# A change to a kernel

A Trainium2 kernel in Tile for eight cores. Each change is traced through the code before it is run; then its result is given, and at the end why.

## The inputs

From the reference program:

~~~python
D_MODEL = 1024
BATCH = 1
SEQ = 512
DEPTH = 1
ATTN_HEADS = 8
ATTN_HEAD_DIM = 64
ATTN_WIDTH = ATTN_HEADS * ATTN_HEAD_DIM
DILATED_PATTERNS = ((128, 1), (512, 4), (2048, 16))
ATTN_BLOCK = 128
DN_HEADS = 4
DN_HEAD_DIM = 128
DN_WIDTH = DN_HEADS * DN_HEAD_DIM
DN_CHUNK = 64
CONV_WIDTH = 4
MIX_WIDTH = ATTN_WIDTH + DN_WIDTH
IN_SECTIONS = (ATTN_WIDTH, ATTN_WIDTH, ATTN_WIDTH, DN_WIDTH, DN_WIDTH, DN_WIDTH, DN_HEADS, DN_HEADS, DN_WIDTH)
IN_COLS = sum(IN_SECTIONS)
D_FF = 2816
NORM_EPS = 1e-6
L2_EPS = 1e-6
INIT_NOISE = 0.02
kernel_name = "hybrid_dilated_attn_gated_deltanet_macaron"
_drawn_inputs = setup_float32
def setup_float32(seed: int = 0) -> dict:
    key = jax.random.key(0)
    ks = jax.random.split(key, 17)
    f32 = jnp.float32
    L = DEPTH
    def normal(k, shape, scale):
        return jax.random.normal(k, shape, f32) * scale
    def gain(k, shape):
        return 1.0 + INIT_NOISE * jax.random.normal(k, shape, f32)
    dt = jnp.exp(jax.random.uniform(ks[9], (L, DN_HEADS), f32, float(np.log(1e-3)), float(np.log(1e-1))))
    return {
        "x": normal(ks[0], (BATCH, SEQ, D_MODEL), 1.0),
        "norm_ffn1": gain(ks[1], (L, D_MODEL)),
        "ffn1_gate": normal(ks[2], (L, D_MODEL, D_FF), D_MODEL ** -0.5),
        "ffn1_up": normal(ks[3], (L, D_MODEL, D_FF), D_MODEL ** -0.5),
        "ffn1_down": normal(ks[4], (L, D_FF, D_MODEL), D_FF ** -0.5),
        "norm_mix": gain(ks[5], (L, D_MODEL)),
        "w_in": normal(ks[6], (L, D_MODEL, IN_COLS), D_MODEL ** -0.5),
        "conv_w": normal(ks[7], (L, CONV_WIDTH, 3 * DN_WIDTH), CONV_WIDTH ** -0.5),
        "a_log": jnp.log(jax.random.uniform(ks[8], (L, DN_HEADS), f32, 1.0, 16.0)),
        "dt_bias": dt + jnp.log(-jnp.expm1(-dt)),
        "dn_norm": gain(ks[10], (L, DN_HEAD_DIM)),
        "w_out": normal(ks[11], (L, MIX_WIDTH, D_MODEL), MIX_WIDTH ** -0.5),
        "norm_ffn2": gain(ks[12], (L, D_MODEL)),
        "ffn2_gate": normal(ks[13], (L, D_MODEL, D_FF), D_MODEL ** -0.5),
        "ffn2_up": normal(ks[14], (L, D_MODEL, D_FF), D_MODEL ** -0.5),
        "ffn2_down": normal(ks[15], (L, D_FF, D_MODEL), D_FF ** -0.5),
        "norm_final": gain(ks[16], (D_MODEL,)),
    }
def setup_float32(seed=0):
    import zlib
    import numpy as np
    out = dict(_drawn_inputs(seed))
    spreads = {}
    factors = {'norm_ffn1': 5.484,
     'norm_mix': 3.799,
     'dn_norm': 6.454,
     'norm_ffn2': 7.997,
     'norm_final': 2.861}
    for name, (base, spread) in spreads.items():
        noise = np.random.default_rng([zlib.crc32(name.encode()), seed]).standard_normal(out[name].shape)
        drawn = base * np.exp(spread * noise) if base else spread * noise
        out[name] = jnp.asarray(drawn.astype(out[name].dtype))
    for name, factor in factors.items():
        out[name] = (out[name] * factor).astype(out[name].dtype)
    return out
def setup_inputs():
    return {k: jnp.asarray(v).astype(jnp.bfloat16) for k, v in setup_float32(0).items()}
~~~

## The kernel

This version passes the check below. Parts that the changes do not touch are left out, as marked.

~~~python
import heapq
import numpy as np
import ml_dtypes
from concourse import mybir, bass
BF = mybir.dt.bfloat16
F32 = mybir.dt.float32
A = mybir.AluOpType
AF = mybir.ActivationFunctionType
ET = mybir.EngineType
ALL = ("core_a", "core_b", "hbm")
G = [list(range(8))]
HT = 256
TO = 32
EPS = 1e-6
FW = (128, 128, 96)
# ... lines 16 to 24 left out
def _const_bf16():
    i = np.arange(128)
# ... lines 27 to 29 left out
    mats = [
        (p == f),
        np.ones((128, 128)),
        np.full((128, 128), 1.0 / 1024),
# ... lines 34 to 40 stand in the diff
    i = np.arange(128)
    p, f = i[:, None], i[None, :]
    return np.stack([np.asarray(m, np.float32) for m in ((p <= f), (p > f), np.ones((128, 128)))], 1)
def _const_taps():
    t = np.zeros((4, 64), np.float32)
    t[3] = 1.0
    return t.astype(ml_dtypes.bfloat16)
def _const_bias():
    p = np.arange(128)[:, None]
    col = np.arange(512)[None, :]
    d = p + 384 - col
    c = ((d >= 0) & (d <= 128)).astype(np.float64)
    c += (d >= 0) & (d % 4 == 0)
    c += (d >= 0) & (d % 16 == 0)
    out = np.full((8, 128, 512), -1e30, np.float32)
    for h in range(8):
        slope = 2.0 ** (-(h + 1))
# ... lines 58 to 75 stand in the diff
        self.n += 1
        heapq.heappush(self.heap, (t, self.n, pri, gen, val))
    def set(self, name, t):
        self.ev[name] = t
        for pri, gen, t0 in self.wait.pop(name, []):
            self.push(max(t, t0), pri, gen, None)
    def rel(self):
        self.relc += 1
# ... lines 84 to 86 left out
    def grant(self):
        self.bwait.sort(key=lambda w: (w[0], w[1]))
        for w in list(self.bwait):
            if self.banks > w[3]:
                self.banks -= 1
                self.bwait.remove(w)
                self.push(max(self.now, w[1]), w[0], w[2], None)
    def advance(self, t, pri, gen, val, eng):
        self.now, self.log, self.relc = t, [], 0
        try:
            y = gen.send(val)
        except StopIteration:
            y = StopIteration
# ... lines 100 to 105 stand in the diff
        for _ in range(self.relc):
# ... lines 107 to 113 stand in the diff
            for e in es:
                self.q[e].append((pri, t + (hop if e != eng else 0.06), self.n, gen, tok, y == ANY))
        elif isinstance(y, (int, float)):
            self.push(t + y, pri, gen, None)
        elif isinstance(y, str):
            self.set(y, t + hop)
            self.push(t + hop, pri, gen, None)
        elif y[0] == "w":
            if y[1] in self.ev:
                self.push(max(t + hop, self.ev[y[1]]), pri, gen, None)
            else:
                self.wait.setdefault(y[1], []).append((pri, gen, t + hop))
        else:
            self.bwait.append((pri, t + hop, gen, y[1]))
# ... lines 128 to 132 left out
    def run(self):
        while True:
            best = None
            for e, q in self.q.items():
                q[:] = [w for w in q if not w[4][0]]
                if q:
                    st = max(self.free[e], min(w[1] for w in q))
                    if best is None or st < best[0]:
                        best = (st, e)
            if self.heap and (best is None or self.heap[0][0] <= best[0]):
                t, _, pri, gen, val = heapq.heappop(self.heap)
                self.now = t
                if gen is None:
                    self.freed()
                else:
                    self.advance(t, pri, gen, val, None)
                continue
# ... lines 150 to 156 stand in the diff
class Eng:
    def __init__(self, flow, key, eng):
        self._f, self._k, self._e = flow, key, eng
    def __getattr__(self, nm):
        fn = getattr(self._e, nm)
        def call(*a, **k):
            o = k.get("out", a[0] if a else None)
# ... lines 164 to 176 stand in the diff
def kernel(tc, ins, outs):
    nc = tc.nc
    out = outs[0]
    x = ins["x"][0]
    w_in = ins["w_in"][0]
    cb_d = nc.inline_tensor(_const_bf16(), "cst_bf")
    cf_d = nc.inline_tensor(_const_f32(), "cst_f32")
# ... lines 184 to 190 stand in the diff
        K = es.enter_context(tc.sbuf_pool(name="work", bufs=2))
        PS = es.enter_context(tc.psum_pool(name="ps", bufs=2))
        def wt(shape, name, dt=BF, tag=None):
            return W.tile(shape, dt, name=name, tag=tag or name)
        def kt(shape, name, dt=BF, bufs=None):
            if bufs is None:
                return K.tile(shape, dt, name=name, tag=name)
            return K.tile(shape, dt, name=name, tag=name, bufs=bufs)
        nc.scalar.preload_act_table_set("natural_log_exp_and_others")
        xn = wt([128, 4, 1024], "xn")
# ... lines 201 to 213 stand in the diff
        def load_gu(n, eng):
            for k in ("gate", "up"):
                t = wt([128, 8, 352], f"ffn{n}_{k}_sb", tag=f"ffn_{k}")
                src = ins[f"ffn{n}_{k}"][0].rearrange("(c p) f -> p c f", p=128)
                ffw[n, k] = (t, src)
        def dma_gu(n, eng):
            for k in ("gate", "up"):
                t, src = ffw[n, k]
# ... lines 222 to 226 left out
        def dma_dn(n, eng):
            t = ffw[n, "down"][0]
            src = ins[f"ffn{n}_down"][0]
# ... lines 230 to 241 left out
        for hh in range(2):
            nc.sync.dma_start(out=xo[32 * hh:32 * hh + 32, :], in_=x[bass.ds(pid * 32 + 256 * hh, 32), :])
        nc.sync.dma_start(out=cb[:], in_=cb_d[:, :, :])
        ident = idt[:]
        ones1 = cb[:, 1, :]
        onesD = cb[:, 2, :]
        NM = [cb[:, 3 + k, :] for k in range(3)]
        Mc = cb[:, 6, :]
        Ut = cf[:, 0, :]
# ... lines 251 to 254 left out
        def wcols(name, parts):
# ... lines 256 to 258 left out
            for off, n in parts:
                nc.sync.dma_start(out=t[:, :, o:o + n],
                                  in_=w_in[:, bass.ds(off, n)].rearrange("(c p) f -> p c f", p=128),
# ... lines 262 to 264 left out
        w_k = wcols("w_k", [(2048 + 128 * hd, 128)])
        w_n = wcols("w_n", [(1024 + 64 * pid, 64), (3072 + hd, 1), (3076 + hd, 1)])
        w_q = wcols("w_q", [(1536 + 128 * hd, 128)])
# ... lines 268 to 274 stand in the diff
        nc.sync.dma_start(out=smb[4:8, :], in_=cwd[:, bass.ds(128 * hd, 128)], allow_slow_non_contiguous=True)
# ... lines 276 to 281 stand in the diff
        bias = wt([128, 512], "bias", F32)
# ... lines 283 to 291 stand in the diff
        x1 = [wt([128, 8, TO], f"x1_{i}", F32) for i in range(2)]
        x2 = [wt([128, 8, TO], f"x2_{i}", F32) for i in range(2)]
        h1s = [wt([128, 8, TO], f"h1s_{i}") for i in range(2)]
        h2s = [wt([128, 8, TO], f"h2s_{i}") for i in range(2)]
        hT = [wt([128, 8, HT], f"hT_{i}") for i in range(2)]
        h2T = [wt([128, 8, HT], f"h2T_{i}") for i in range(2)]
        ys = [wt([128, 8, 8, TO], f"ys_{i}") for i in range(2)]
        yr = [wt([128, 8, HT], f"yr_{i}") for i in range(2)]
        ms = [wt([128, 8, 2, TO], f"ms_{i}") for i in range(2)]
        mr = [wt([128, 8, 2, TO], f"mr_{i}") for i in range(2)]
        on = [wt([128, HT], f"on_{i}") for i in range(2)]
        raw = wt([128, 3, 515], "raw")
# ... lines 304 to 329 stand in the diff
            nc.vector.memset(ffw[2, "down"][0][0:1, 1:3, 0:1], 0.0)
            dma_gu(2, nc.sync)
            dma_dn(2, nc.sync)
        def f2(t):
            return t[:].rearrange("p s c t -> p s (c t)")
        def a2a(dst, src):
            with tc.collective(replica_groups=G, shared_outs=[dst], sems=1) as cc:
                (recv,) = cc.sems
                inc = cc.remote_dma_broadcast_einops(dst, src, remote_sem=recv, rearrange="R p S f -> S p R f")
                cc.wait_inc(recv, inc, acquire=[dst])
        def ag(dst, src, pat="R p f -> S p R f"):
            with tc.collective(replica_groups=G, shared_outs=[dst], sems=1) as cc:
                (recv,) = cc.sems
                inc = cc.remote_dma_broadcast_einops(dst, src, remote_sem=recv, repeat=pat)
                cc.wait_inc(recv, inc, acquire=[dst])
        BIG, SMALL = 2.25, 1.2
        def bank(shape, dt=F32, res=0):
            yield ("ps", res)
            return PS.tile(shape, dt, name="p", tag="p", bufs=8)
        def copy(e, dst, src):
            if e == DVE:
                V.tensor_copy(dst, src)
# ... lines 352 to 362 stand in the diff
            ss = kt([128, 1], "x_ss", F32)
            junk = kt([128, 1024], "x_junk")
            yield eng
            if eng == ACT:
                AC.activation(junk[:], xn[:, a, :], AF.Square, accum_out=ss[:])
            else:
                V.scalar_tensor_tensor(junk[:], xn[:, a, :], 1.0, xn[:, a, :], A.mult, A.mult, accum_out=ss[:])
# ... lines 370 to 374 left out
            V.tensor_scalar(xs[:], xn[:, a, :], ss[:], None, A.mult)
            yield ("w", "gains")
            for h in range(2):
                ps = yield from bank([128, 4, 128], BF)
                yield PE
                for c in range(4):
# ... lines 381 to 390 stand in the diff
                    AC.mul(dst[:, c, :], ps[:, c, :], gv[:, c:c + 1])
            F.rel()
            yield f"xT{a}{h}"
        def s_xown():
            ps = yield from bank([128, 8, 64], BF)
            yield PE
            for c in range(8):
                T.transpose(ps[:, c, :], xo[:, 128 * c:128 * c + 128], ident[0:64, 0:64])
# ... lines 399 to 407 stand in the diff
            F.rel()
            yield ACT
            AC.activation(naexp[:], sc_f[:, 0:1], AF.Exp)
            yield DVE
            V.tensor_scalar(naexp[:], naexp[:], -1.0, None, A.mult)
# ... lines 413 to 418 left out
        def silu_steps(dst, src, pdim, cols, nm, rel=True):
# ... lines 420 to 441 left out
        def s_ffn(n, hh, hx, wait, ysend, pri):
            for w in wait:
                yield ("w", w)
            wg, wu = ffw[n, "gate"][0], ffw[n, "up"][0]
            hid = kt([128, 3, HT], "hid")
            F.spawn(s_down(n, hh, hid, ysend, pri), pri)
            for m in range(3):
                gw = FW[m]
                ps = yield from bank([128, 2, HT], res=2)
                for k, w in enumerate((wg, wu)):
                    for dc in range(8):
                        if dc % 2 == 0:
                            yield PE
                        T.matmul(ps[:gw, k, :], w[:, dc, 128 * m:128 * m + gw], hx(dc), start=dc == 0, stop=dc == 7)
                F.spawn(s_ffgate(n, hh, m, ps, hid), pri)
# ... lines 457 to 511 stand in the diff
            yield DVE
            V.scalar_tensor_tensor(x1[hh][:], ps[:], 0.5, xoT[:, :, 32 * hh:32 * hh + 32], A.mult, A.add)
            F.rel()
            yield from rnorm_steps(x1[hh][:], g_mix, h1s[hh][:], f"xg1{hh}")
            ag(hT[hh][:].rearrange("p c (r t) -> p c r t", t=TO), h1s[hh][:], "R p c t -> S p c R t")
            yield BIG
            yield f"hT{hh}"
        def s_mixer(hh):
            yield ("w", f"hT{hh}")
            hv = hT[hh]
            p0 = 3 * hh
            def proj(w):
                ps = yield from bank([128, HT])
                for dc in range(8):
                    if dc % 2 == 0:
# ... lines 527 to 532 stand in the diff
            for a in range(2):
                for dc in range(8):
                    if dc % 4 == 0:
                        yield PE
                    T.matmul(psn[:, a, :], hv[:, dc, 128 * a:128 * a + 128], w_n[:, dc, :], start=dc == 0, stop=dc == 7)
            F.spawn(s_decay(hh, psn), 1 + p0)
            ps = yield from proj(w_q)
            F.spawn(s_kq(hh, 1, ps), 2 + p0)
            ps = yield from proj(w_vg)
# ... lines 542 to 549 stand in the diff
            nm = "kq"[i]
            e = yield ANY
            copy(e, raw[:, i, 3 + t0:3 + t0 + HT], ps[:])
            F.rel()
            yield ("w", "consts")
            psc = yield from bank([128, HT])
            yield PE
            for j in range(4):
                T.matmul(psc[:], diag[:, i, j, :], raw[:, i, t0 + j:t0 + j + HT], start=j == 0, stop=j == 3)
# ... lines 559 to 565 stand in the diff
            rr = kt([128, HT], nm + "_r", F32)
            yield ACT
            AC.activation(rr[:], pss[:], AF.Ln, bias=epst[:])
            F.rel()
            yield ACT
            AC.activation(rr[:], rr[:], AF.Exp, scale=-0.5)
            kn = kt([128, HT], nm + "_n")
# ... lines 573 to 577 left out
            sv[hh, nm] = kn
            yield f"{nm}n{hh}"
            yield ("w", f"bec{hh}")
            psq = yield from bank([128, 2, 128])
            yield PE
            for c in range(2):
                T.matmul(psq[:, c, :], sv[hh, "k"][:, 128 * c:128 * c + 128], kn[:, 128 * c:128 * c + 128], start=True, stop=True)
            if i == 0:
# ... lines 586 to 609 stand in the diff
                        V.tensor_scalar(kd[:, c, :], psa[:, c, :], be[:, c, 127:128], None, A.mult)
                    else:
                        AC.mul(kd[:, c, :], psa[:, c, :], be[:, c, 127:128])
                F.rel()
                sv[hh, "kd"] = kd
                yield f"kd{hh}"
            else:
                at = kt([128, 2, 128], "at")
                yield DVE
                V.tensor_tensor(at[:], psq[:], sv[hh, "BEc"][:], A.mult)
# ... lines 620 to 631 stand in the diff
            V.tensor_scalar(Z[:, :, 0], psn[:, :, 64], -1.0, None, A.mult)
            V.tensor_scalar(Z[:, :, 1], psn[:, :, 65], sc_f[:, 1:2], None, A.add)
            za = kt([128, 2, 2], "za", F32)
            V.scalar_tensor_tensor(za[:], Z[:], -1.0, Z[:], A.mult, A.max)
            yield ACT
            AC.activation(za[:], za[:], AF.Exp, scale=-1.0)
            AC.activation(za[:], za[:], AF.Ln, bias=1.0)
            yield DVE
            sp = kt([128, 2, 2], "sp", F32)
            V.scalar_tensor_tensor(sp[:], Z[:], 0.0, za[:], A.max, A.add)
            graw = kt([128, 2], "graw", F32)
            V.tensor_scalar(graw[:], sp[:, :, 1], naexp[:], None, A.mult)
# ... lines 644 to 696 stand in the diff
                e = yield ANY
                copy(e, dst, src)
                F.rel()
            pa = yield from bank([128, 128], BF)
            yield PE
            T.transpose(pa[:], O[0], ident)
# ... lines 703 to 718 left out
            for l in (0, 1, 2):
# ... lines 720 to 722 left out
                pb = yield from bank([128, 2, 128])
# ... lines 724 to 727 left out
                XY = kt([128, 2, 128], f"XY{c}")
                yield from evac(XY[:, 0:n, :], pb[:, 0:n, :])
# ... lines 730 to 737 stand in the diff
                T.matmul(pb[:, 1, :], O[l + 1], Y, start=True, stop=True)
                PP = kt([128, 2, 128], f"PP{c}")
                yield from evac(PP[:], pb[:])
                pb = yield from bank([128, 2, 128])
                yield PE
                T.matmul(pb[:, 0, :], ident, X, start=True, stop=False)
                T.matmul(pb[:, 0, :], PP[:, 1, :], X, start=False, stop=True)
                T.matmul(pb[:, 1, :], ident, ident, start=True, stop=False)
# ... lines 746 to 748 left out
        def s_vg(hh, ps):
            t0 = HT * hh
# ... lines 751 to 776 left out
        def s_chain(hh):
# ... lines 778 to 781 left out
            vn, kn, qe, at, kd = sv[hh, "vn"], sv[hh, "k"], sv[hh, "qe"], sv[hh, "at"], sv[hh, "kd"]
            neg, EG = sv[hh, "neg"], sv[hh, "EG"]
            for c in range(2):
                S = St[0]
# ... lines 786 to 826 left out
        def s_out(hh, c, pso):
# ... lines 828 to 834 left out
            dst = ms[hh][0:64, 4 * c:4 * c + 4, 0, :]
# ... lines 836 to 841 left out
        def s_aqk(hh, ps):
            t0 = HT * hh
# ... lines 844 to 850 left out
        def s_attn(hh, a):
# ... lines 852 to 858 left out
            nm = kt([128, 1], "a_nm", F32)
# ... lines 860 to 886 left out
            V.tensor_tensor(ms[hh][64:128, 4 * a:4 * a + 4, 0, :], pav[64:128].rearrange("p (s t) -> p s t", t=TO), dn[64:128].rearrange("p (s t) -> p s t", t=TO), A.mult)
            F.rel()
            yield f"a_o{hh}{a}"
        def s_wout(hh):
            for c in range(2):
                yield ("w", f"o{hh}{c}")
                yield ("w", f"a_o{hh}{c}")
# ... lines 894 to 900 stand in the diff
            V.tensor_tensor(ss[:], pr[:, :, 0, :], pr[:, :, 1, :], A.add)
            yield ACT
            AC.activation(ss[:], ss[:], AF.Ln, bias=epst[0:64, :], scale=1.0 / 128)
# ... lines 904 to 919 stand in the diff
            yield from rnorm_steps(x2[hh][:], g_ffn2, h2s[hh][:], f"xg2{hh}")
            ag(h2T[hh][:].rearrange("p c (r t) -> p c r t", t=TO), h2s[hh][:], "R p c t -> S p c R t")
            yield BIG
# ... lines 923 to 975 stand in the diff
~~~

## The check

Each version is built for the chip and then run in the instruction-level simulator with its race detector on. The run must end, and the outputs must be finite and agree with the reference within bounds. A version can fail by a data race, a semaphore race, a deadlock, NaN or inf, wrong values, a read of memory that it has not written, or a refusal by the build. The simulator fills memory that was never written with NaN and refuses most reads of bytes that still belong to an earlier tile. Tile gives a tile its slot at its first write; tiles of one tag take their slots in the order in which the code first writes them, while other ready work may be reordered; a deadlock over slots is found when the kernel is built.

## Change 1, to the kernel above

~~~diff
--- before.py
+++ after.py
@@ -34,7 +34,7 @@
         -1.0 * ((p < f) & blk(8)),
         -1.0 * ((p < f) & blk(32) & ~blk(8)),
         -1.0 * ((p < f) & ~blk(32)),
-        (p <= f),
+        np.where(p > f, -1e30, 0.0),
     ]
     return np.stack([np.asarray(m, np.float32) for m in mats], 1).astype(ml_dtypes.bfloat16)
 def _const_f32():
@@ -58,18 +58,19 @@
         b = -slope * d + np.log(np.maximum(c, 1e-9))
         out[h] = np.where(c > 0, b, -1e30)
     return out
-PE, ACT, DVE, ANY = "pe", "act", "dve", "any"
+PE, ACT, DVE, POOL, ANY = "pe", "act", "dve", "pool", "any"
 class Flow:
-    HOP = {PE: 0.19, ACT: 0.13, DVE: 0.13, None: 0.0}
+    HOP = {PE: 0.19, ACT: 0.13, DVE: 0.13, POOL: 0.13, None: 0.0}
     def __init__(self):
         self.n = 0
         self.ev, self.wait = {}, {}
-        self.free = {PE: 0.0, ACT: 0.0, DVE: 0.0}
-        self.q = {PE: [], ACT: [], DVE: []}
+        self.free = {PE: 0.0, ACT: 0.0, DVE: 0.0, POOL: 0.0}
+        self.q = {PE: [], ACT: [], DVE: [], POOL: []}
         self.heap = []
         self.banks, self.bwait = 8, []
         self.log, self.relc = [], 0
         self.now = 0.0
+        self.cold = 0.0
     def spawn(self, gen, pri, at=None):
         self.push(self.now if at is None else at, pri, gen, None)
     def push(self, t, pri, gen, val):
@@ -100,6 +101,11 @@
         c = sum(x for _, x in self.log)
         assert all(e == eng for e, _ in self.log), (eng, self.log)
         if eng:
+            if eng == PE:
+                if t - self.free[PE] > 2.0:
+                    self.cold = t + 3.0
+                if t < self.cold:
+                    c *= 1.6
             t = t + c
             self.free[eng] = t
         hop = self.HOP[eng]
@@ -107,7 +113,7 @@
             self.push(t + 0.1, -1, None, None)
         if y is StopIteration:
             return
-        if y in (PE, ACT, DVE, ANY):
+        if y in (PE, ACT, DVE, POOL, ANY):
             es = (ACT, DVE) if y == ANY else (y,)
             tok = [False]
             self.n += 1
@@ -150,7 +156,7 @@
             if best is None:
                 break
             st, e = best
-            w = min((w for w in self.q[e] if w[1] <= st + 0.04), key=lambda w: w[:3])
+            w = min((w for w in self.q[e]), key=lambda w: (max(0.0, w[1] - st) + 0.08 * w[0], w[2]))
             w[4][0] = True
             self.advance(max(st, w[1]), w[0], w[3], e if w[5] else None, e)
         assert not self.wait and not self.bwait, (list(self.wait), len(self.bwait))
@@ -164,13 +170,23 @@
             n = 1
             for d in o.shape[1:]:
                 n *= d
-            f32 = any(getattr(x, "dtype", None) == F32 for x in a)
+            big = [x for x in (*a, *k.values()) if isinstance(x, bass.AP) and (n == 1 or x.free_size() > 1)]
+            sc = sum(isinstance(x, bass.AP) for x in (*a, *k.values())) - len(big) if n > 1 else 0
+            f32 = any(x.dtype == F32 for x in big)
+            ps = any("PS" in str(x.space).upper() for x in big)
             if self._k == PE:
-                c = max(0.027, n * 0.00047) * (4 if a[1].dtype == F32 else 1)
+                c = max(0.027, n * 0.00051) * (4 if a[1].dtype == F32 else 1)
             elif self._k == DVE:
-                c = 0.066 + n * (0.00104 if f32 else 0.00052) + (0.5 if "accum_out" in k else 0)
+                if nm in ("tensor_copy", "tensor_scalar"):
+                    r = 1.04 if f32 else 0.52
+                    r = r if ps else r / 2
+                else:
+                    r = 1.04 if f32 or "accum_out" in k else 0.52
+                c = 0.066 + n * r * 0.001 + 0.06 * sc
+            elif self._k == POOL:
+                c = 0.1 + n * 0.00205
             else:
-                c = 0.07 + n * 0.00082
+                c = 0.05 + n * 0.00082 + (0 if ps else 0.045) + 0.09 * sc
             self._f.log.append((self._k, c))
             return fn(*a, **k)
         return call
@@ -184,7 +200,7 @@
     tp_d = nc.inline_tensor(_const_taps(), "cst_taps")
     bias_d = nc.inline_tensor(_const_bias(), "cst_bias")
     F = Flow()
-    V, AC, T, _ = Eng(F, "dve", nc.vector), Eng(F, "act", nc.scalar), Eng(F, "pe", nc.tensor), None
+    V, AC, T, GP = Eng(F, "dve", nc.vector), Eng(F, "act", nc.scalar), Eng(F, "pe", nc.tensor), Eng(F, "pool", nc.gpsimd)
     from contextlib import ExitStack
     with ExitStack() as es:
         W = es.enter_context(tc.sbuf_pool(name="w", bufs=1))
@@ -201,13 +217,14 @@
         cb = wt([128, 7, 128], "cb")
         cf = wt([128, 3, 128], "cf", F32)
         xr = x.rearrange("(a p) d -> p a d", p=128)
-        gn = wt([32, 128], "gn")
+        gn = wt([8, 128], "gn")
         idt = wt([128, 128], "idt")
         nc.scalar.dma_start(out=idt[:], in_=cb_d[:, 0, :])
-        for i, nm in enumerate(("norm_ffn1", "norm_mix", "norm_ffn2", "norm_final")):
+        def gain_rows(nm):
             src = ins[nm]
             src = src[0] if len(src.shape) == 2 else src[:]
-            nc.scalar.dma_start(out=gn[8 * i:8 * i + 8, :], in_=src.rearrange("(c p) -> c p", p=128))
+            return src.rearrange("(c p) -> c p", p=128)
+        nc.scalar.dma_start(out=gn[:], in_=gain_rows("norm_ffn1"))
         for a in range(2):
             nc.sync.dma_start(out=xn[:, a, :], in_=xr[:, a, :])
         ffw = {}
@@ -268,7 +285,7 @@
         w_vg = wcols("w_vg", [(2560 + 64 * pid, 64), (3080 + 64 * pid, 64)])
         w_a = wcols("w_a", [(64 * pid, 64), (512 + 64 * pid, 64)])
         nc.sync.dma_start(out=cf[:], in_=cf_d[:, :, :])
-        smb = wt([33, 128], "smb")
+        smb = wt([88, 128], "smb")
         nc.vector.memset(smb[:], 0.0)
         cwd = ins["conv_w"][0]
         nc.sync.dma_start(out=smb[0:4, :], in_=cwd[:, bass.ds(512 + 128 * hd, 128)], allow_slow_non_contiguous=True)
@@ -276,6 +293,8 @@
         nc.sync.dma_start(out=smb[8:12, 0:64], in_=cwd[:, bass.ds(1024 + 64 * pid, 64)], allow_slow_non_contiguous=True)
         nc.sync.dma_start(out=smb[8:12, 64:128], in_=tp_d[:, :], allow_slow_non_contiguous=True)
         nc.sync.dma_start(out=smb[32:33, 64:128], in_=ins["dn_norm"][0:1, bass.ds(64 * par, 64)], allow_slow_non_contiguous=True)
+        for i, nm in enumerate(("norm_mix", "norm_ffn2", "norm_final")):
+            nc.sync.dma_start(out=smb[64 + 8 * i:72 + 8 * i, :], in_=gain_rows(nm))
         sc_b = wt([128, 2], "sc_b")
         nc.sync.dma_start(out=sc_b[:, 0:1], in_=ins["a_log"][0:1, bass.ds(hd, 1)].broadcast_to([128, 1]), allow_slow_non_contiguous=True)
         nc.sync.dma_start(out=sc_b[:, 1:2], in_=ins["dt_bias"][0:1, bass.ds(hd, 1)].broadcast_to([128, 1]), allow_slow_non_contiguous=True)
@@ -283,9 +302,9 @@
         nc.sync.dma_start(out=bias[:], in_=bias_d[bass.ds(pid, 1), :, :].rearrange("o p f -> p (o f)"))
         xT = wt([128, 8, 512], "xT")
         xoT = wt([128, 8, 64], "xoT")
-        gains = wt([128, 32], "gains", F32)
-        g_ffn1, g_mix, g_ffn2, g_fin = (gains[:, 8 * i:8 * i + 8] for i in range(4))
-        smf = wt([128, 33], "smf", F32)
+        g_ffn1 = wt([128, 8], "g_ffn1", F32)
+        smf = wt([128, 88], "smf", F32)
+        g_mix, g_ffn2, g_fin = (smf[:, 64 + 8 * i:72 + 8 * i] for i in range(3))
         sc_f = wt([128, 2], "sc_f", F32)
         naexp = wt([128, 1], "naexp", F32)
         diag = wt([128, 3, 4, 128], "diag")
@@ -304,26 +323,30 @@
         vaug = wt([128, 4, 128], "vaug")
         aqT = wt([64, 512], "aqT")
         akT = wt([64, 512], "akT")
-        ys2, yr2, og, wo = [], [], [], []
+        ys2, yr2, wo = [], [], []
+        ysb, yrb = [], []
+        ob = [wt([128, HT], f"ob_{i}") for i in range(2)]
+        for i in range(2):
+            nc.vector.memset(ob[i][:], 0.0)
         St = [None]
         sv = {}
-        def late_tiles():
-            for i in range(2):
-                wo.append(wt([128, 4, 1024], f"wo_{i}", tag=("xn", "xT")[i]))
+        w_out = ins["w_out"][0]
+        def load_wo(i):
+            wo.append(wt([128, 4, 1024], f"wo_{i}", tag=("xn", "wo_1")[i]))
+            for p in (0, 64):
+                V.tensor_copy(wo[i][p:p + 1, 0, 0:1], ys[i][p:p + 1, 7, 7, TO - 1:TO])
+            nc.sync.dma_start(out=wo[i][0:64], in_=w_out[512 + 256 * i:768 + 256 * i, :].rearrange("(r p) d -> p r d", p=64))
+            nc.sync.dma_start(out=wo[i][64:128], in_=w_out[256 * i:256 * i + 256, :].rearrange("(r p) d -> p r d", p=64))
+        def late_loads():
             load_gu(2, None)
             load_dn(2, None)
+            ys2.append(wt([128, 8, 8, TO], "ys2", tag="ys_0"))
+            yr2.append(wt([128, 8, HT], "yr2", tag="yr_0"))
+            yb = wt([128, 2, 8, 8, TO // 2], "ysb", tag="ys_1")
+            rb = wt([128, 2, 8, HT // 2], "yrb", tag="yr_1")
             for i in range(2):
-                ys2.append(wt([128, 8, 8, TO], f"ys2_{i}", tag=f"ys_{i}"))
-                yr2.append(wt([128, 8, HT], f"yr2_{i}", tag=f"yr_{i}"))
-        w_out = ins["w_out"][0]
-        def late_loads():
-            late_tiles()
-            for i in range(2):
-                nc.vector.memset(wo[i][0:1, 0, 0:1], 0.0)
-                nc.vector.memset(wo[i][64:65, 0, 0:1], 0.0)
-            for i in range(2):
-                nc.sync.dma_start(out=wo[i][0:64], in_=w_out[512 + 256 * i:768 + 256 * i, :].rearrange("(r p) d -> p r d", p=64))
-                nc.sync.dma_start(out=wo[i][64:128], in_=w_out[256 * i:256 * i + 256, :].rearrange("(r p) d -> p r d", p=64))
+                ysb.append(yb[:, i])
+                yrb.append(rb[:, i])
             for k in ("gate", "up"):
                 for q in range(2):
                     nc.vector.memset(ffw[2, k][0][0:1, 4 * q, 0:1], 0.0)
@@ -352,11 +375,11 @@
             else:
                 AC.copy(dst, src)
         def s_gains():
-            ps = yield from bank([128, 32], BF)
-            yield PE
-            T.transpose(ps[:], gn[:], ident[0:32, 0:32])
-            yield DVE
-            V.tensor_copy(gains[:], ps[:])
+            ps = yield from bank([128, 8], BF)
+            yield PE
+            T.transpose(ps[:], gn[:], ident[0:8, 0:8])
+            yield DVE
+            V.tensor_copy(g_ffn1[:], ps[:])
             F.rel()
             yield "gains"
         def s_xrow(a, eng):
@@ -381,10 +404,10 @@
                     T.transpose(ps[:, c, :], xs[:, 512 * h + 128 * c:512 * h + 128 * c + 128], ident)
                 F.spawn(s_xev(a, h, ps), 1 if a < 2 else 2)
         def s_xev(a, h, ps):
-            e = yield ANY
+            e = yield (ANY if a < 2 else DVE)
             gv = g_ffn1[:, 4 * h:4 * h + 4]
             dst = xT[:, 4 * h:4 * h + 4, 128 * a:128 * a + 128]
-            if e == DVE:
+            if e != ACT:
                 V.tensor_tensor(dst, ps[:], gv.unsqueeze(2).broadcast_to([128, 4, 128]), A.mult)
             else:
                 for c in range(4):
@@ -399,9 +422,9 @@
             e = yield ANY
             copy(e, xoT[:], ps[:])
             F.rel()
-            ps = yield from bank([128, 33], BF)
-            yield PE
-            T.transpose(ps[:], smb[:], ident[0:33, 0:33])
+            ps = yield from bank([128, 88], BF)
+            yield PE
+            T.transpose(ps[:], smb[:], ident[0:88, 0:88])
             yield DVE
             V.tensor_copy(smf[:], ps[:])
             V.tensor_copy(sc_f[:], sc_b[:])
@@ -457,55 +480,63 @@
             yield f"gu{n}{hh}"
         def s_down(n, hh, hid, ysend, pri):
             wd = ffw[n, "down"][0]
-            for m in range(3):
-                yield ("w", f"hid{n}{hh}{m}")
-            for dp in range(4):
-                ps = yield from bank([128, 2, HT], res=2)
-                for j in range(2):
-                    dc = 2 * dp + j
-                    yield PE
-                    for m in range(3):
-                        T.matmul(ps[:, j, :], wd[:FW[m], m, 128 * dc:128 * dc + 128], hid[:FW[m], m, :], start=m == 0, stop=m == 2)
-                F.spawn(s_evac(n, hh, dp, ps, ysend), pri)
-        def s_evac(n, hh, dp, ps, ysend):
+            grps = [(0, TO)] if (n, hh) != (2, 1) else [(0, TO // 2), (TO // 2, TO)]
+            hv = hid[:].rearrange("p m (s t) -> p m s t", t=TO)
+            for gi, (ta, tb) in enumerate(grps):
+                pss = [None] * 4
+                for m in range(3):
+                    yield ("w", f"hid{n}{hh}{m}")
+                    for dp in range(4):
+                        if m == 0:
+                            pss[dp] = yield from bank([128, 2, 8, tb - ta], res=2)
+                        for j in range(2):
+                            dc = 2 * dp + j
+                            yield PE
+                            T.matmul(pss[dp][:, j], wd[:FW[m], m, 128 * dc:128 * dc + 128], hv[:FW[m], m, :, ta:tb], start=m == 0 and j == 0, stop=m == 2, skip_group_check=True)
+                        if m == 2:
+                            F.spawn(s_evac(n, hh, gi, dp, pss[dp], ysend), pri)
+        def s_evac(n, hh, gi, dp, ps, ysend):
+            if (n, hh) == (2, 1):
+                ysend = ysb[gi]
             dst = ysend[:, :, 2 * dp:2 * dp + 2, :].rearrange("p s j t -> p j s t")
-            srcp = ps[:].rearrange("p j (s t) -> p j s t", t=TO)
             e = yield ANY
-            copy(e, dst, srcp)
-            F.rel()
-            yield f"y{n}{hh}{dp}"
+            copy(e, dst, ps[:])
+            F.rel()
+            yield f"y{n}{hh}{dp}" if (n, hh) != (2, 1) else f"y{n}{hh}{dp}{gi}"
         def reduce8(rv, ps):
             for r in range(8):
                 T.matmul(ps[:].rearrange("p c t -> p (c t)"), ident, rv[:, r, :], start=r == 0, stop=r == 7)
-        def s_xg(dst, xv, gain, ev):
-            yield DVE
-            V.tensor_tensor(dst, xv, gain.unsqueeze(2).broadcast_to([128, 8, TO]), A.mult)
+        def s_xg(dst, xv, gain, ev, nt):
+            yield DVE
+            V.tensor_tensor(dst, xv, gain.unsqueeze(2).broadcast_to([128, 8, nt]), A.mult)
             yield ev
-        def rnorm_steps(xv, gain, h, ev):
-            xg = kt([128, 8, TO], "n_xg", F32)
-            sq = kt([128, 8, TO], "n_sq")
-            F.spawn(s_xg(xg[:], xv, gain, ev), 1)
+        def rnorm_steps(xv, gain, h, ev, nt=TO):
+            xg = kt([128, 8, nt], f"n_xg{nt}", F32)
+            sq = kt([128, 8, nt], f"n_sq{nt}")
+            F.spawn(s_xg(xg[:], xv, gain, ev, nt), 1)
             yield ACT
             AC.activation(sq[:], xv, AF.Square)
-            ps = yield from bank([128, TO])
+            ps = yield from bank([128, nt])
             yield PE
             for c in range(8):
                 T.matmul(ps[:], onesD, sq[:, c, :], start=c == 0, stop=c == 7)
             yield ACT
-            r = kt([128, TO], "n_r", F32)
+            r = kt([128, nt], f"n_r{nt}", F32)
             AC.activation(r[:], ps[:], AF.Ln, bias=epst[:])
             F.rel()
             yield ACT
             AC.activation(r[:], r[:], AF.Exp, scale=-0.5)
             yield ("w", ev)
             yield DVE
-            V.tensor_tensor(h, xg[:], r[:].unsqueeze(1).broadcast_to([128, 8, TO]), A.mult)
+            V.tensor_tensor(h, xg[:], r[:].unsqueeze(1).broadcast_to([128, 8, nt]), A.mult)
             yield 0.0
         def s_post1(hh):
             for dp in range(4):
                 yield ("w", f"y1{hh}{dp}")
             a2a(yr[hh][:], f2(ys[hh]))
-            yield BIG
+            yield DVE
+            load_wo(hh)
+            yield BIG - 0.13
             ps = yield from bank([128, 8, TO])
             yield PE
             reduce8(yr[hh], ps)
@@ -527,6 +558,9 @@
                         yield PE
                     T.matmul(ps[:], w[:, dc, :], hv[:, dc, :], start=dc == 0, stop=dc == 7)
                 return ps
+            if hh == 1:
+                yield DVE
+                late_loads()
             ps = yield from proj(w_k)
             F.spawn(s_kq(hh, 0, ps), 1 + p0)
             psn = yield from bank([128, 2, 66])
@@ -542,8 +576,6 @@
             F.spawn(s_vg(hh, ps), 2 + p0)
             ps = yield from proj(w_a)
             F.spawn(s_aqk(hh, ps), 3 + p0)
-            if hh == 1:
-                late_loads()
         def s_kq(hh, i, ps):
             t0 = HT * hh
             p0 = 3 * hh
@@ -559,7 +591,11 @@
             k = kt([128, HT], nm + "_k")
             yield from silu_steps(k[:], psc[:], 128, HT, nm)
             sq = kt([128, HT], nm + "_sq")
-            V.tensor_tensor(sq[:], k[:], k[:], A.mult)
+            if i == 0:
+                V.tensor_tensor(sq[:], k[:], k[:], A.mult)
+            else:
+                yield POOL
+                GP.tensor_tensor(sq[:], k[:], k[:], A.mult)
             pss = yield from bank([128, HT])
             yield PE
             T.matmul(pss[:], ones1, sq[:], start=True, stop=True)
@@ -586,24 +622,23 @@
                 O = [kt([128, 2, 128], f"O{l}") for l in range(3)]
                 N = kt([128, 2, 128], "N")
                 sv[hh, "O"] = O
-                yield ("w", f"be0{hh}")
-                yield DVE
-                V.tensor_tensor(O[0][:], psq[:], sv[hh, "BE0"][:], A.mult)
-                for c in range(2):
-                    F.spawn(s_inv(hh, c), 1 + p0, self_at())
                 yield DVE
                 V.tensor_tensor(N[:], psq[:], sv[hh, "BEc"][:], A.mult)
                 F.rel()
-                for l in (1, 2):
-                    yield DVE
-                    V.tensor_tensor(O[l][:], N[:], NM[l].unsqueeze(1).broadcast_to([128, 2, 128]), A.mult)
-                yield f"O{hh}"
+                yield DVE
+                V.tensor_tensor(O[0][:], N[:], NM[0].unsqueeze(1).broadcast_to([128, 2, 128]), A.mult)
+                sv[hh, "O"] = O
+                yield f"O0{hh}"
+                for c in range(2):
+                    F.spawn(s_inv(hh, c), 1 + p0)
+                F.spawn(s_omask(hh, 1, N), 1 + p0)
+                F.spawn(s_omask(hh, 2, N), 1 + p0)
                 psa = yield from bank([128, 2, 128], BF)
                 yield PE
                 for c in range(2):
                     T.transpose(psa[:, c, :], kn[:, 128 * c:128 * c + 128], ident)
                 kd = kt([128, 2, 128], "kd")
-                be = sv[hh, "BE"]
+                be = sv[hh, "BEc"]
                 for c in range(2):
                     e = yield ANY
                     if e == DVE:
@@ -620,12 +655,14 @@
                 F.rel()
                 sv[hh, "at"] = at
                 qe = kt([128, 2, 128], "qe")
-                yield DVE
-                V.tensor_tensor(qe[:], sv[hh, "EG"][:], kn[:].rearrange("p (c t) -> p c t", c=2), A.mult)
+                yield POOL
+                GP.tensor_tensor(qe[:], sv[hh, "EG"][:], kn[:].rearrange("p (c t) -> p c t", c=2), A.mult)
                 sv[hh, "qe"] = qe
                 yield f"at{hh}"
-        def self_at():
-            return F.now + 0.45
+        def s_omask(hh, l, N):
+            yield DVE if l == 1 else POOL
+            (V if l == 1 else GP).tensor_tensor(sv[hh, "O"][l][:], N[:], NM[l].unsqueeze(1).broadcast_to([128, 2, 128]), A.mult)
+            yield f"Om{hh}{l}"
         def s_decay(hh, psn):
             Z = kt([128, 2, 2], "Z", F32)
             yield DVE
@@ -644,53 +681,42 @@
             lg = kt([128, 2, 128], "lg", F32)
             for c in range(2):
                 V.tensor_scalar(lg[:, c, :], On, graw[:, c:c + 1], None, A.mult)
-            nsp = kt([128, 2], "nsp", F32)
-            V.tensor_scalar(nsp[:], sp[:, :, 0], -1.0, None, A.mult)
             psg = yield from bank([128, 2])
             yield PE
             T.matmul(psg[:], Ut, graw[:], start=True, stop=True)
             psd = yield from bank([128, 2, 128])
             for c in range(2):
                 yield PE
-                T.matmul(psd[:, c, :], lg[:, c, :], Ut, start=True, stop=True)
+                T.matmul(psd[:, c, :], lg[:, c, :], Ut, start=c == 0, stop=False, skip_group_check=True)
+            EG = kt([128, 2, 128], "EG", F32)
+            yield ACT
+            AC.activation(EG[:], psd[:], AF.Exp)
             gc = kt([128, 2], "gc", F32)
-            D = kt([128, 2, 128], "D", F32)
-            yield DVE
-            V.tensor_tensor(gc[:], psg[:], sp[:, :, 0], A.add)
+            yield DVE
+            V.scalar_tensor_tensor(gc[:], psg[:], -1.0, sp[:, :, 0], A.mult, A.subtract)
+            yield PE
             for c in range(2):
-                V.tensor_scalar(D[:, c, :], psd[:, c, :], gc[:, c:c + 1], nsp[:, c:c + 1], A.subtract, A.min)
-            E = kt([128, 2, 128], "E", F32)
-            yield ACT
-            AC.activation(E[:], D[:], AF.Exp)
-            sv[hh, "BE"] = E
-            F.spawn(s_eg(hh, psg, psd), 2 + 3 * hh, F.now + 0.4)
+                T.matmul(psd[:, c, :], ident, Mc, start=False, stop=True, skip_group_check=True)
             BEc = kt([128, 2, 128], "BEc", F32)
-            yield DVE
-            V.tensor_tensor(BEc[:], E[:], Mc.unsqueeze(1).broadcast_to([128, 2, 128]), A.mult)
-            sv[hh, "BEc"] = BEc
+            for c in range(2):
+                yield ACT
+                AC.activation(BEc[:, c, :], psd[:, c, :], AF.Exp, bias=gc[:, c:c + 1])
+            F.rel()
+            sv[hh, "BEc"], sv[hh, "EG"] = BEc, EG
             yield f"bec{hh}"
-            BE0 = kt([128, 2, 128], "BE0", F32)
-            yield DVE
-            V.tensor_tensor(BE0[:], E[:], NM[0].unsqueeze(1).broadcast_to([128, 2, 128]), A.mult)
-            sv[hh, "BE0"] = BE0
-            yield f"be0{hh}"
+            eg = kt([128, 2], "eg", F32)
+            yield ACT
+            AC.activation(eg[:], psg[:], AF.Exp)
+            F.rel()
+            neg = kt([128, 2], "neg", F32)
+            yield DVE
+            V.tensor_scalar(neg[:], eg[:], -1.0, None, A.mult)
+            sv[hh, "neg"] = neg
+            yield f"eg{hh}"
             yield ACT
             AC.copy(vaug[:, 2 * hh:2 * hh + 2, 64:128], psn[:, :, 0:64])
             F.rel()
             yield f"va{hh}"
-        def s_eg(hh, psg, psd):
-            EG = kt([128, 2, 128], "EG", F32)
-            eg = kt([128, 2], "eg", F32)
-            yield ACT
-            AC.activation(EG[:], psd[:], AF.Exp)
-            AC.activation(eg[:], psg[:], AF.Exp)
-            F.rel()
-            F.rel()
-            neg = kt([128, 2], "neg", F32)
-            yield DVE
-            V.tensor_scalar(neg[:], eg[:], -1.0, None, A.mult)
-            sv[hh, "EG"], sv[hh, "neg"] = EG, neg
-            yield f"eg{hh}"
         def s_inv(hh, c):
             O = [o[:, c, :] for o in sv[hh, "O"]]
             def evac(dst, src):
@@ -730,8 +756,7 @@
                 if l == 2:
                     break
                 X, Y = XY[:, 0, :], XY[:, 1, :]
-                if l == 0:
-                    yield ("w", f"O{hh}")
+                yield ("w", f"Om{hh}{l + 1}")
                 pb = yield from bank([128, 2, 128])
                 yield PE
                 T.matmul(pb[:, 0, :], Y, O[l + 1], start=True, stop=True)
@@ -894,7 +919,6 @@
             a2a(mr[hh][:].rearrange("p r k t -> p r (k t)"), ms[hh][:].rearrange("p s k t -> p s (k t)"))
             yield SMALL
             m = mr[hh][:]
-            mf = kt([128, 8, TO], "mf")
             ss = kt([64, 4, TO], "w_ss", F32)
             pr = m[0:64, :, 1, :].rearrange("p (h two) t -> p h two t", two=2)
             yield DVE
@@ -904,16 +928,13 @@
             yield ACT
             AC.activation(ss[:], ss[:], AF.Exp, scale=-0.5)
             yield DVE
-            V.tensor_copy(mf[64:128], m[64:128, :, 0, :])
-            yield DVE
-            V.tensor_tensor(mf[0:64].rearrange("p (h two) t -> p h two t", two=2),
-                            m[0:64, :, 0, :].rearrange("p (h two) t -> p h two t", two=2),
-                            ss[:].unsqueeze(2).broadcast_to([64, 4, 2, TO]), A.mult)
+            md = m[0:64, :, 0, :].rearrange("p (h two) t -> p h two t", two=2)
+            V.tensor_tensor(md, md, ss[:].unsqueeze(2).broadcast_to([64, 4, 2, TO]), A.mult)
             ps = yield from bank([128, 8, TO])
             for dc in range(8):
                 yield PE
                 for r in range(8):
-                    T.matmul(ps[:, dc, :], wo[r // 4][:, r % 4, 128 * dc:128 * dc + 128], mf[:, r, :], start=r == 0, stop=r == 7)
+                    T.matmul(ps[:, dc, :], wo[r // 4][:, r % 4, 128 * dc:128 * dc + 128], m[:, r, 0, :], start=r == 0, stop=r == 7)
             yield DVE
             V.tensor_tensor(x2[hh][:], x1[hh][:], ps[:], A.add)
             F.rel()
@@ -923,53 +944,65 @@
             yield f"h2T{hh}"
         def s_ffn2(hh):
             yield ("w", f"h2T{hh}")
-            yield from s_ffn(2, hh, lambda dc: h2T[hh][:, dc, :], ["gu20"] if hh else [], ys2[hh], 7)
-        def s_post2(hh):
+            yield from s_ffn(2, hh, lambda dc: h2T[hh][:, dc, :], ["gu20"] if hh else [], ys2[0], 7)
+        def s_post2(hh, gi):
+            nt = TO if hh == 0 else TO // 2
+            t0 = nt * gi
             for dp in range(4):
-                yield ("w", f"y2{hh}{dp}")
-            a2a(yr2[hh][:], f2(ys2[hh]))
-            yield BIG
-            ps = yield from bank([128, 8, TO])
-            yield PE
-            reduce8(yr2[hh], ps)
-            x3 = kt([128, 8, TO], "x3", F32)
-            yield DVE
-            V.scalar_tensor_tensor(x3[:], ps[:], 0.5, x2[hh][:], A.mult, A.add)
-            F.rel()
-            yT = kt([128, 8, TO], "yT")
-            yield from rnorm_steps(x3[:], g_fin, yT[:], f"xg3{hh}")
+                yield ("w", f"y2{hh}{dp}" + (f"{gi}" if hh else ""))
+            if hh == 0:
+                src, rv = ys2[0], yr2[0]
+            else:
+                src, rv = ysb[gi], yrb[gi]
+            a2a(rv[:], src[:].rearrange("p s c t -> p s (c t)"))
+            yield BIG if hh == 0 else BIG - 0.7
+            ps = yield from bank([128, 8, nt])
+            yield PE
+            reduce8(rv[:], ps)
+            x3 = kt([128, 8, nt], f"x3{nt}", F32)
+            yield DVE
+            V.scalar_tensor_tensor(x3[:], ps[:], 0.5, x2[hh][:, :, t0:t0 + nt], A.mult, A.add)
+            F.rel()
+            yT = kt([128, 8, nt], f"yT{nt}")
+            yield from rnorm_steps(x3[:], g_fin, yT[:], f"xg3{hh}{gi}", nt)
             pn = yield from bank([128, 2, 128], BF)
             yield PE
             for c in range(8):
                 g = c // 2
-                T.transpose(pn[32 * g:32 * g + 32, c % 2, :], yT[:, c, :], ident, tile_position=(0, 32 * g))
-            yield DVE
-            V.tensor_copy(on[hh][:], pn[:].rearrange("p a t -> p (a t)"))
+                T.transpose(pn[32 * g:32 * g + nt, c % 2, :], yT[:, c, :], ident, tile_position=(0, 32 * g))
+            yield DVE
+            if nt == TO:
+                V.tensor_copy(on[hh][:], pn[:].rearrange("p a t -> p (a t)"))
+                o = on[0]
+            else:
+                o = ob[gi]
+                for g in range(4):
+                    V.tensor_copy(o[32 * g:32 * g + nt], pn[32 * g:32 * g + nt].rearrange("p a t -> p (a t)"))
             F.rel()
             yield 0.0
-            og = wt([128, 8, HT], f"og_{hh}", tag=f"hT_{hh}")
-            ag(og[:], on[hh][:])
+            og = wt([128, 8, HT], f"og_{hh}{gi}", tag=("hT_0", "hT_1", "h2T_0")[hh + gi])
+            ag(og[:], o[:])
             for g in range(4):
-                eng = nc.sync if g % 2 == 0 else nc.scalar
-                eng.dma_start(out=out[0][256 * hh:256 * hh + 256, 256 * g:256 * g + 256].rearrange("(r t) f -> t r f", t=TO), in_=og[32 * g:32 * g + 32, :, :])
+                nc.sync.dma_start(out=out[0][256 * hh:256 * hh + 256, 256 * g:256 * g + 256].rearrange("(r t) f -> t r f", t=TO)[t0:t0 + nt], in_=og[32 * g:32 * g + nt, :, :])
         nc.vector.memset(raw[:, :, 0:3], 0.0)
         nc.vector.memset(vaug[:, :, 0:64], 1.0)
         for i in range(2):
             nc.vector.memset(ms[i][64:128, :, 1, :], 0.0)
         with tc.manual_schedule(engines={ET.PE, ET.Activation, ET.DVE}):
-            F.spawn(s_gains(), 0, 3.2)
+            F.spawn(s_gains(), 0, 4.2)
             F.spawn(s_xrow(0, ACT), 1, 2.7)
             F.spawn(s_xrow(1, DVE), 1, 3.6)
             F.spawn(s_xrow(2, ACT), 4, 9.5)
             F.spawn(s_xrow(3, DVE), 4, 9.6)
-            F.spawn(s_ffn(1, 0, lambda dc: xT[:, dc, 0:256], ["xT00", "xT01", "xT10", "xT11"], ys[0], 2), 2, 8.0)
+            F.spawn(s_ffn(1, 0, lambda dc: xT[:, dc, 0:256], ["xT00", "xT01", "xT10", "xT11"], ys[0], 2), 2, 8.3)
             F.spawn(s_ffn(1, 1, lambda dc: xT[:, dc, 256:512], ["xT20", "xT21", "xT30", "xT31", "gu10"], ys[1], 3), 3, 8.0)
             F.spawn(s_xown(), 6, 22.5)
             for hh in range(2):
                 F.spawn(s_post1(hh), 0)
                 F.spawn(s_mixer(hh), 1 + 3 * hh)
                 F.spawn(s_chain(hh), 1)
-                F.spawn(s_wout(hh), 1)
+                F.spawn(s_wout(hh), 0)
                 F.spawn(s_ffn2(hh), 7)
-                F.spawn(s_post2(hh), 6 - 6 * hh)
+                F.spawn(s_post2(hh, 0), 6 - 3 * hh)
+            F.spawn(s_post2(1, 1), 0)
             F.run()
~~~

### Trace

1. Hunks in order.
- `Mc` becomes 0 / -1e30.
- `Flow` gains POOL, a cold clock and a new choice key; `Eng` costs change; `GP` is added.
- `gn` shrinks to [8,128]. `smb` and `smf` grow to 88, and three gains move to rows 64 to 87.
- `ob` is added. `load_wo` splits from `late_loads`, and `wo_1` gets its own tag. `ysb`/`yrb` take tags `ys_1`/`yr_1`.
- `s_gains`, `s_xev` and `s_xown` follow these changes.
- `s_down` holds four banks with m outermost; (2,1) runs in two token groups.
- `rnorm_steps` takes `nt`. `s_post1` calls `load_wo`.
- `s_mixer(1)` calls `late_loads` first.
- `s_kq`, `s_omask`, `s_decay` and `s_inv` change masks and events.
- `s_wout` drops `mf`. `s_post2` takes `gi`.

2. Mask by addition. `psd[m,f]` is G_f, from `lg` against `Ut`, and `psg[p]` is G_p. `gc` is -G_p - sp0, so `Exp(psd + gc)` is exp(G_f - G_p - sp0). At p<=f this is the old E. At p>f, -1e30 is added through `ident`; bf16 holds it, 0 times it is 0, and Exp gives 0 with no inf. Column 127 has p<=127 everywhere, so `be[:, c, 127:128]` from `BEc` equals the old value. `O[0]` = N*NM[0], with NM[0] nonzero only at p<f, matches. Values agree.

3. Do the `psd` flags hold? c=0 has start=True and clears the bank's bits. c=1 has start=False and lands on clear bits in other columns, so it overwrites. The later `ident, Mc` matmuls add where bits are set. The Trainium skill's PSUM page gives exactly this rule and allows a synchronised mid-group read. `EG` reads all of `psd` on ACT before PE adds the mask; Tile orders PE after that read. Closed.

4. `s_down` banks. For 32 tokens, [128,2,8,32] fp32 is 2048 bytes, one bank. m=0 j=0 starts and j=1 overwrites clear bits; m=1 and m=2 (96 rows) add. For 16 tokens it is 1024 bytes under the same flags. Four of eight banks stay held while `hid` m=1 and m=2 come. `s_ffn` needs `banks > 2`: 4 free gives 3, then 3 gives 2, and `s_ffgate` owns the releases. Could two `s_down` hold three each? The first asks at priority 2 well before `hid110` exists, so it completes its four first. No cycle is visible.

5. Release counts in `s_decay`: `psd` after `BEc`, `psg` after `eg`, `psn` after `va`. Three for three. Events `bec` and `eg` remain; `be0` and `O` lose their printed waiters. `EG` and `BEc` enter `sv` before `bec` fires, and `s_kq` waits on it before either use. `Om1` and `Om2` are waited for at l=0 and l=1, before `O[l + 1]` is used.

6. GpSimd operands: `k`, `sq`, `EG`, `kn`, `qe`, `N`, `NM` and `O[2]` are all SBUF. The skill forbids only PSUM there. Consumers are on PE or behind Tile's semaphores. `s_xev` with a>=2 receives None, and `e != ACT` then takes the DVE branch. Legal.

7. `load_wo(0)` takes the `xn` slot. Its first write waits for the last `xn` reader. Rows 2 and 3 start near 9.5, and `s_ffn(1,1)` depends on them; `s_post1(0)` comes about ten microseconds later. The copies read `ys[i][p,7,7,31]`, written by dp=3, which was awaited. The DMAs then overwrite the marker cell under a WAW edge. `late_loads` follows `hT1`, hence every ffn1 gate and up matmul, and the second half's down matmuls and `reduce8`; the first half's come earlier only in the modelled order, so the reused gate, up, down, `ys` and `yr` tags are likely free. It also runs earlier than before, ahead of `s_ffn2`.

8. The halves. `yb[:, i]` is [128,8,8,16], and 2*8*8*16*2 bytes = 4096, as `ys_1`. `yrb[i]` is [128,8,128]. Group 0 covers tokens 0 to 15, group 1 16 to 31; `x2[..., t0:t0 + nt]` and the output slice match. `ob` is zeroed in full, and only rows 32g to 32g+15 are copied from `pn` and stored, so unwritten PSUM rows are never read. `og_11` reuses `h2T_0`, last read by ffn2(0).

9. `s_wout` scales `mr` in place on partitions 0 to 63 and PE reads `m[:, r, 0, :]`; rows 64 to 127 arrive by the exchange. Same operands as `mf` had.

10. Moved read: who writes `g_mix` before its first read? Formerly `s_gains`, early. Now it is `V.tensor_copy(smf[:], ps[:])` in `s_xown`, spawned at 22.5 with priority 6. `s_xg` in `s_post1(0)` has no "w" on it, and neither has the read of `xoT`. Only the modelled order protects them. A rough count: ffn(1,0) starts at 8.3, its 64 interleaved matmuls at 0.13 plus the cold cost end near 17.7, the last `hid` near 19.5, y near 21.8, the exchange near 24.2, `reduce8` near 25.4, then x1 and `s_xg`.

11. Does `s_xown` get PE by then? A waiting priority 6 scores 0.48; ffn(1,1), ready 0.06 later, scores 0.30 and wins. But between m tiles `s_ffn` is off the PE queue for a 0.19 hop, and the bank held by `s_xown` can stall its `banks > 2` request, which opens gaps. Two PE turns fit only narrowly on this count; the event times are too coarse to decide. The step stays open as a risk.

12. Weighing: arithmetic, flags, slots, shapes and event names close. The riskiest new access is `g_mix` from `smf`, whose protection is the spawn of `s_xown` at 22.5 ahead of the `yield BIG - 0.13` exchange. If that order slipped, it would show as a read of unwritten memory. The forecast is a pass, with that reservation.

Verdict before the run: it passes the check (chance of passing: 64 in 100).

### Result

The version read memory that it had not written, or went out of bounds.

~~~text
concourse.bass_interp.WorkerFailure: Worker process crashed during simulation: 1 (exit code 1), 3 (exit code 1), 4 (exit code 1), 5 (exit code 1), 6 (exit code 1), 7 (exit code 1), 8 (exit code 1)
Worker 1 raised RuntimeError: Attempt to read data for sbuf tensor smf_165 (id: 27) accessed memory that's uninitialized
(The other workers' errors are in this exception's `raised`, and on stderr.)
~~~

## Trying a fix

Step 10 found this fault and step 11 left it open: worker 1's uninitialised `smf_165` is the `smf` whose columns 64 to 71 now hold `g_mix`. `s_post1(0)` needs an event that follows the writes; `consts`, likely set in `s_xown`, should also cover `xoT`, `sc_f` and `naexp`, the latter two unguarded in `s_decay`.

~~~diff
--- before.py
+++ after.py
@@ -538,4 +538,5 @@
             load_wo(hh)
             yield BIG - 0.13
+            yield ("w", "consts")
             ps = yield from bank([128, 8, TO])
             yield PE
~~~

The wait puts `s_xown`'s copies before `s_xg` in program order, so Tile orders the read after them. It is taken before the bank, so it holds none, and `ffn(1,1)` can finish without it. Risks are that `consts` is set at a left-out line, and that the first fault hid another, in the halves or the reused tags. A changed modelled order delays the first half, which rather favours `load_wo(1)` and `late_loads`. A pass is likelier. Chance of passing: 76 in 100.

The patched version passed the check.

The pass confirms that the wait puts the writes before `s_xg`; the patched version was not run on a chip. It cures the fault. That `consts` follows the `smf` and `naexp` writes was a guess at left-out lines. The wait also holds back `reduce8`, which needs nothing from `s_xown`, and `x1`, which needs only `xoT` from it, perhaps until `diag` is built. `s_decay` still has no wait of its own for `sc_f` or `naexp`.

## Why change 1 failed

By the code, generators emit instructions in the order `Flow` chooses, and Tile finds dependencies from accesses already emitted; a read emitted before its write gets no wait for that write. Before the change `g_mix` came from `s_gains`, and every `s_xrow` waited for `gains` ahead of `xT`, so an event chain stood before `s_post1`. By the code, a chip would be harmed too: the gain multiply would use whatever `smf` held (not run).

The trace in hindsight. Steps 10 to 12 reached the place and dropped it. Step 11 computed 0.30 against 0.48, then left the case open on gaps in the PE queue. It weighed PE turns alone. `s_xown` also needs `yield ANY` for `xoT` and `yield DVE` for `smf`, at 0.48 each, while `s_xg` at priority 1 scores 0.08.

Step 12 called the spawn at 22.5 a protection, but a spawn only queues the generator and does not fix when its write is emitted. The patched version puts an event there instead.

Step 1 listed "a new choice key", but no step compared it with the removed `w[1] <= st + 0.04`, which leaves out a turn 0.06 away. Step 2 passed over the old `A.min` clamp; it is idle at p<=f because `graw` is not positive, so its conclusion stands.

To carry over. When a change moves a buffer's writer into another generator, or alters the key that picks generators, look for an event that puts the write before the read. Without one, the order of emission has to be worked out over every engine turn and bank that the writer must pass through.
